# A change to a kernel

A Trainium2 kernel in raw Bass. Each change is traced through the code before it is run; then its result is given, and at the end why.

## The inputs

From the reference program:

~~~python
D_MODEL = 1024
BATCH = 1
SEQ = 256
DEPTH = 1
CONV_DIM = 512
CONV_WIDTH = 31
GLA_HEADS = 4
GLA_DK = 128
GLA_DV = 256
GLA_LOWRANK = 16
GLA_TAU = 16.0
GLA_CHUNK = 64
QK_DIM = GLA_HEADS * GLA_DK
V_DIM = GLA_HEADS * GLA_DV
N_BRANCH = 2
N_GROUPS = 4
EXPERTS_PER_GROUP = 8
N_EXPERTS = N_GROUPS * EXPERTS_PER_GROUP
TOP_K = 2
D_EXPERT = 512
EPS = 1e-6
N_MOD = 6
IN_SIZES = (2 * CONV_DIM, QK_DIM, QK_DIM, V_DIM, V_DIM, GLA_LOWRANK, N_BRANCH * D_MODEL)
IN_DIM = 2 * CONV_DIM + 2 * QK_DIM + 2 * V_DIM + GLA_LOWRANK + N_BRANCH * D_MODEL
DEPTH_2 = 2
D_MIX = D_MODEL
HEAD_DIM = 64
RWKV_WIDTH = D_MIX // 2
RWKV_HEADS = RWKV_WIDTH // HEAD_DIM
MOBA_WIDTH = D_MIX - RWKV_WIDTH
MOBA_HEADS = MOBA_WIDTH // HEAD_DIM
DECAY_LORA = 64
ICLR_LORA = 64
GATE_LORA = 128
RWKV_PROJ = 3 * RWKV_WIDTH + DECAY_LORA + ICLR_LORA + GATE_LORA
MOBA_PROJ = 3 * MOBA_WIDTH
D_PROJ = RWKV_PROJ + MOBA_PROJ
LNX_EPS = 64e-5
MOBA_BLOCK = 256
MOBA_TOPK = 3
MOBA_Q_CHUNK = 16
MEM_LEN = 256
def setup_inputs(seed=0):
    out = dict(first_inputs(seed))
    for name, value in second_inputs(seed + 1).items():
        if name != "x":
            out[name + "_2"] = value
    return out
def setup_inputs(seed=0):
    import zlib
    import numpy as np
    out = dict(_drawn_inputs(seed))
    spreads = {}
    factors = {'g_norm1': 3.083,
     'b_dw': 6.805,
     'g_conv_ln': 5.958,
     'b_conv_ln': 8.0,
     'b_conv_pw': 8.0,
     'b_a2': 8.0,
     'g_gla_norm': 5.902,
     'b_router_g': 8.0,
     'b_router_e': 8.0,
     'final_norm_g_2': 2.861,
     'ffn1_norm_g_2': 4.603,
     'mix_norm_g_2': 3.033,
     'rwkv_a0_2': 3.18,
     'rwkv_k_k_2': 4.798,
     'rwkv_k_a_2': 3.936,
     'rwkv_ln_g_2': 5.639,
     'rwkv_ln_b_2': 6.058,
     'xattn_norm_g_2': 8.0,
     'mem_norm_g_2': 8.0,
     'ffn2_norm_g_2': 5.871}
    for name, (base, spread) in spreads.items():
        noise = np.random.default_rng([zlib.crc32(name.encode()), seed]).standard_normal(out[name].shape)
        drawn = base * np.exp(spread * noise) if base else spread * noise
        out[name] = jnp.asarray(drawn.astype(out[name].dtype))
    for name, factor in factors.items():
        out[name] = (out[name] * factor).astype(out[name].dtype)
    return out
~~~

## The kernel

This version passes the check below. Parts that the changes do not touch are left out, as marked.

~~~python
import concourse.bass as bass
from concourse import mybir
import itertools
from contextlib import ExitStack
import numpy as np
F32 = mybir.dt.float32
ALU = mybir.AluOpType
ACT = mybir.ActivationFunctionType
AX = mybir.AxisListType
P = 128
SEQ = 256
D = 1024
KD = D // P
# ... lines 14 to 19 left out
GH, GDK, GDV, LOWRANK, TAU = 4, 128, 256, 16, 16.0
NG, EPG, NE, DE = 4, 8, 32, 512
DEPTH_2 = 2
W = 512
HD = 64
NH = 8
RB = 32
XH, XHD = 4, 256
D_FF = 2816
LNX_EPS = 64e-5
# ... lines 30 to 36 left out
HEADS = 11
# ... lines 38 to 41 left out
C_LEV = 1
C_LEVT = 7
C_LOWER = 8
# ... lines 45 to 70 left out
NDIST = 3 * P
# ... lines 72 to 111 left out
def build(nc, a, out):
    ctx = ExitStack()
    with ctx:
        def sem(name):
            return ctx.enter_context(nc.semaphore(name))
        def sb(name, shape, where=None):
            return (where or ctx).enter_context(nc.sbuf_tensor(name, [P] + shape, F32))
        bank = [ctx.enter_context(nc.psum_tensor(f"bank{n}", [P, 512], F32)) for n in range(8)]
        x = sb("x", [NT, D])
        xT = sb("xT", [KD, SEQ])
        xs = sb("xs", [NT, D])
# ... lines 123 to 128 stand in the diff
        eye = K[:, EYE, :]
        ones = K[:, ONES, :]
# ... lines 131 to 151 left out
        def flat(t):
            return t.rearrange("p a b -> p (a b)")
# ... lines 154 to 161 left out
            def sync(self, back=0):
                self.eng.wait_ge(self.s, self.base + self.n - back)
# ... lines 164 to 269 left out
        AT = sb("AT", [3, GH * P], mix)
# ... lines 271 to 317 left out
        proj_act = sem("proj_act")
        proj_dve = sem("proj_dve")
# ... lines 320 to 378 left out
        BY_DVE = [0, 1, 6, 7, 9, 10]
        BY_ACT = [g for g in range(G_N) if g not in BY_DVE]
# ... lines 381 to 396 left out
        pT = sb("pT", [14, SEQ], mix2)
        lw = sb("lw", [4, SEQ], mix2)
        cw = sb("cw", [4, SEQ], mix2)
        aT = sb("aT", [4, SEQ], mix2)
        kk = sb("kk", [4, SEQ], mix2)
        R2 = sb("R2", [4, P], mix2)
        KK2 = sb("KK2", [4, P], mix2)
        bon = sb("bon", [4, SEQ], mix2)
        gT = sb("gT", [4, SEQ], mix2)
        vt = sb("vt", [NT, W], mix2)
# ... lines 407 to 413 left out
        gm = sb("gm", [KD, SEQ], moba)
# ... lines 415 to 420 left out
        mats = ExitStack()
# ... lines 422 to 427 left out
        Lt = xs[:, 0, :].rearrange("p (c n) -> p c n", c=2)
        Loff = xs[:, 1, :].rearrange("p (c n) -> p c n", c=2)
        X = pT[:, 8:12, :].rearrange("p (c a) t -> p c (a t)", c=2)
# ... lines 431 to 436 left out
        U = lw[:, :, :].rearrange("p a b -> p (a b)").rearrange("p (c n) -> p c n", c=2)
# ... lines 438 to 440 left out
        kx = sb("kx", [KD, SEQ], xat)
# ... lines 442 to 449 left out
        bias_dram = nc.dram_tensor("bias_by_distance", (NH, P, NDIST), F32)
        up_full = {s: sem(f"up_full{s}") for s in (1, 3)}
        mem_loaded = sem("mem_loaded")
# ... lines 453 to 458 left out
        bias_loaded = sem("bias_loaded")
# ... lines 460 to 462 left out
        lora_act = sem("lora_act")
        heads_psum = sem("heads_psum")
        hid_g = sem("hid_g")
        kk_sq = sem("kk_sq")
        kk_ss = sem("kk_ss")
        kk_rs = sem("kk_rs")
# ... lines 469 to 471 left out
        fac_ready = sem("fac_ready")
# ... lines 473 to 477 left out
        at_t = sem("at_t")
# ... lines 479 to 481 left out
        mat_full = sem("mat_full")
        mat_dve = sem("mat_dve")
        mat_act = sem("mat_act")
        inv_init = sem("inv_init")
# ... lines 486 to 493 left out
        yy_psum = sem("yy_psum")
# ... lines 495 to 501 stand in the diff
        bonus_ready = sem("bonus_ready")
        ycat = sem("ycat")
        gm_ready = sem("gm_ready")
        kv_psum = sem("kv_psum")
        kv_act = sem("kv_act")
        k_stored = sem("k_stored")
        v_stored = sem("v_stored")
        kv_loaded = sem("kv_loaded")
# ... lines 510 to 531 left out
        def sync1(sp):
# ... lines 533 to 559 left out
            def expert_piece(e2, p):
# ... lines 561 to 564 left out
                else:
                    src = a["w2"][0, e2 + e].rearrange("(p k) n -> p k n", p=P)
                    sp.dma_start(down_rows(p), src[:, 2 * half:2 * half + 2, :]).then_inc(moe_full[p // 2], 16)
# ... lines 568 to 573 left out
            with sp.Fori(0, PAIRS - 1) as i:
                for p in range(PIECES):
                    if p % 2 == 0 and p < 8:
                        sp.wait_ge(hid_up, i * 4 + (p // 2 + 1))
                    elif p % 2 == 0:
# ... lines 579 to 588 stand in the diff
                st(nc.gpsimd.memset(one_each[32 * q:32 * q + 1, :], 1.0))
# ... lines 590 to 626 left out
        def tensor1(pe):
# ... lines 628 to 700 left out
            def level(l):
# ... lines 702 to 704 left out
                else:
                    pe.wait_ge(proj_dve, 4)
# ... lines 707 to 712 left out
                else:
                    for h in range(GH):
                        last = nc.tensor.matmul(bank[6][:, h * P:(h + 1) * P], k[:, h, 0:P], q[:, h, P:SEQ],
# ... lines 716 to 722 stand in the diff
                if l > 0:
# ... lines 724 to 901 left out
        def vector1(dve):
# ... lines 903 to 918 left out
            def ada_take(i):
                dve.wait_ge(ada_psum, i + 1)
                if i == 3:
                    nc.vector.tensor_copy(mcol[:, 0:2, :].rearrange("p a k -> p (a k)"),
                                          bank[5][:, 0:2 * KD]).then_inc(ada_taken, 1)
                elif 6 <= i < 10:
                    hs = slice((i % 2) * 64, (i % 2) * 64 + 64)
                    nc.vector.tensor_copy(mcol[hs, (i - 2) // 2, :], bank[5][hs, 0:KD]).then_inc(ada_taken, 1)
                else:
                    n = {4: 0, 5: 1, 10: 2, 11: 3}.get(i, i - 8)
                    r = rows[:, n // 2, (n % 2) * 512:(n % 2 + 1) * 512]
                    dve.wait_ge(rows_loaded, ROWS)
                    nc.vector.tensor_tensor(r, bank[5][:, :], r, ALU.add).then_inc(ada_taken, 1)
# ... lines 932 to 950 left out
            def convolve(n):
                for tap in itertools.islice(taps, n):
                    for k in range(4):
                        src = zpad[:, k, tap:tap + SEQ]
                        if tap == 0:
                            st(nc.vector.tensor_scalar(cz[:, k, :], src, wd[:, k, 0:1],
                                                       column(cols, C1, "b_dw")[:, k:k + 1], ALU.mult, ALU.add))
                            continue
                        st.sync(back=3)
                        ins = nc.vector.scalar_tensor_tensor(out=cz[:, k, :], in0=src, scalar=wd[:, k, tap:tap + 1],
                                                             in1=cz[:, k, :], op0=ALU.mult, op1=ALU.add)
                        if tap == CONV_WIDTH - 1 and k == 3:
                            ins.then_inc(conv_ready, 1)
                        else:
                            st(ins)
# ... lines 966 to 969 left out
            dve.wait_ge(pool_steps, FILLED)
            for p in range(2):
                dve.wait_ge(proj_full, G_A + p + 1)
                dve.wait_ge(proj_act, p + 1)
# ... lines 974 to 989 stand in the diff
                for c in range(2):
                    h = 2 * p + c
                    last = nc.vector.tensor_scalar(dec[:, h, :], bank[(G_DEC + p) % NB][:, c * SEQ:(c + 1) * SEQ],
# ... lines 993 to 1000 stand in the diff
            st.sync()
            for h in range(GH):
                st(nc.vector.tensor_tensor_scan(cum[:, h, :], ones256[:, :], dec[:, h, :], 0.0, ALU.mult, ALU.add))
# ... lines 1004 to 1508 left out
        MP, MP_DVE, MP_ACT = 13, 11, 2
        N_HEADS, N_LORA = 8, 8
        N_AT = NH + XH
        KAPPA = float(np.exp(-0.5))
        FB = NGRP
        MATS = [("KK", 0, "B", 0), ("B", 0, "KK", 0), ("KK", 1, "B", 1), ("B", 1, "KK", 1),
# ... lines 1515 to 1524 stand in the diff
            return t[:, 4 * e:4 * e + 4, :]
# ... lines 1526 to 1529 left out
        def heads4(t):
            return t.rearrange("p (h t) -> p h t", t=P)
        def sync2(sp):
            def load(s, src, k, n):
                sp.dma_start(slot_w(s, k, n), src).then_inc(w_full[s], 16)
# ... lines 1535 to 1615 left out
        def pool2(pool):
# ... lines 1617 to 1620 left out
            for l in range(DEPTH_2):
# ... lines 1622 to 1626 left out
                nc.gpsimd.tensor_tensor(gm[:, :, :], memT[:, :, :],
                                        column(lc, C2, "mem_g").unsqueeze(2).to_broadcast([P, KD, SEQ]),
                                        ALU.mult).then_inc(gm_ready, 1)
                norm_rstd(pool, l * 4 + 5)
                pool.wait_ge(kv_act, l * 8 + 4)
                pool.sem_inc(pool_passed, 1)
                pool.dma_start(k_dram.ap(), flat(k_out[:, :, :])).then_inc(k_stored, 16)
                pool.wait_ge(kv_act, l * 8 + 8)
                pool.sem_inc(pool_passed, 1)
                pool.dma_start(v_dram.ap(), flat(v_out[:, :, :])).then_inc(v_stored, 16)
                pool.wait_ge(k_stored, (l + 1) * 16)
                pool.wait_ge(v_stored, (l + 1) * 16)
                pool.wait_ge(ycat, l + 1)
                pool.sem_inc(pool_passed, 1)
                pool.dma_start(flat(kx[:, :, :]), k_dram.ap()).then_inc(kv_loaded, 16)
                pool.dma_start(flat(vx[:, :, :]), v_dram.ap()).then_inc(kv_loaded, 16)
                norm_rstd(pool, l * 4 + 6)
# ... lines 1644 to 1656 left out
        def tensor2(pe):
# ... lines 1658 to 1705 left out
            def project(l, m):
# ... lines 1707 to 1721 left out
                else:
                    t = m - 11
                    for part in range(2):
                        s = wait_piece2(pe, J_MIX + 5 + part, l)
                        w = slot_w(s, KD, 512)[:, :, 256:512] if part == 0 else slot_w(s, KD, 256)
                        for k in range(KD):
                            last = nc.tensor.matmul(b[:, part * 256:(part + 1) * 256], xT[:, k, t * P:(t + 1) * P],
                                                    w[:, k, :], start=(k == 0), stop=(k == KD - 1))
# ... lines 1730 to 1741 stand in the diff
                        ms_ = slice(m * P, (m + 1) * P)
                        if kind == 0:
                            last = nc.tensor.matmul(o, lora[0:64, ms_], pT[0:64, 12, :], start=True, stop=True)
                        elif kind == 1:
                            last = nc.tensor.matmul(o, lora[64:P, ms_], pT[64:P, 12, :], start=True, stop=True)
# ... lines 1747 to 1785 stand in the diff
                    if h >= 2:
# ... lines 1787 to 1791 left out
                def turned(h):
                    pe.wait_ge(at_p, l * N_AT + (h + 1))
                    if h >= 2:
                        pe.wait_ge(at_tc, l * N_AT + (h - 1))
# ... lines 1796 to 1798 left out
                    last.then_inc(at_t, 1)
                def values(h):
                    pe.wait_ge(at_tc, l * N_AT + (h + 1))
                    r = slice((h % 2) * 64, (h % 2) * 64 + 64)
                    o = bank[2 + h // 4][r, ((h // 2) % 2) * SEQ:((h // 2) % 2 + 1) * SEQ]
                    hs = slice(h * 64, (h + 1) * 64)
# ... lines 1805 to 1857 stand in the diff
                    for h in range(NH):
                        for r in (low, high):
                            last = nc.tensor.matmul(b[r, hcols(h)], lhs[r, ch, hcols(h)], rhs[r, ch, hcols(h)],
                                                    start=True, stop=True)
                    return last
                for n in range(1, 6):
                    q = l * N_INV + 2 * (n - 1)
                    for ch in range(2):
                        if n == 1:
                            pe.wait_ge(inv_init, l * 2 + ch + 1)
# ... lines 1868 to 1874 stand in the diff
                            pe.wait_ge(inv_ys, q - 2 + ch + 1)
                        blockwise(bank[2 * ch], Y, Pm, ch).then_inc(inv_x, 1)
                        blockwise(bank[2 * ch + 1], Pm, Y, ch).then_inc(inv_y, 1)
                vs = [slice((2 * (h % 4) + h // 4) * HD, (2 * (h % 4) + h // 4 + 1) * HD) for h in range(NH)]
                first, cross_, second = slice(0, P), slice(P, 2 * P), slice(2 * P, 3 * P)
                for ch in range(2):
                    pe.wait_ge(inv_xs, l * N_INV + 8 + ch + 1)
                    for h in range(NH):
# ... lines 1883 to 1889 stand in the diff
                                            start=True, stop=True)
# ... lines 1891 to 1964 left out
            def group_norm(l):
                for n in range(2):
                    pe.wait_ge(yy_taken, l * 2 + n + 1)
                    nc.tensor.matmul(bank[n][:, :], K[:, HEADS, :], flat(xT[:, 2 * n:2 * n + 2, :]),
                                     start=True, stop=True).then_inc(heads_psum, 1)
                mixer_out(l, 0, (4, 5, 6, 7))
                for n in range(2):
                    pe.wait_ge(gn_sq, l * 2 + (n + 1))
# ... lines 1973 to 1979 stand in the diff
                raw_transposes(pe, l * 4 + 6)
# ... lines 1981 to 2029 left out
            for l in range(DEPTH_2):
                raw_transposes(pe, l * 4 + 4)
                ffn(l, 0)
                raw_transposes(pe, l * 4 + 5)
# ... lines 2034 to 2041 stand in the diff
                raw_transposes(pe, l * 4 + 7)
                ffn(l, 1)
        def scalar2(act, st):
# ... lines 2045 to 2061 left out
            def mixer(l):
# ... lines 2063 to 2065 left out
                for k in range(4):
                    st(nc.scalar.activation(kk[:, k, :], pT[:, 4 + k, :], ACT.Copy,
                                            scale=column(lc, C2, "k_k")[:, k:k + 1]))
                st.sync()
                nc.scalar.activation(flat(cw[:, :, :]), flat(kk[:, :, :]), ACT.Square).then_inc(kk_sq, 1)
                act.wait_ge(shifted, l * 7 + 7)
                nc.scalar.activation(pT[0:64, 12, :], pT[0:64, 12, :], ACT.Tanh).then_inc(lo_ready, 1)
                nc.scalar.activation(pT[:, 13, :], pT[:, 13, :], ACT.Sigmoid).then_inc(lo_ready, 1)
                for m in range(11, 13):
# ... lines 2075 to 2084 stand in the diff
                    if kind < 2:
                        for c in range(2):
                            m = 2 * pair + c
                            last = nc.scalar.activation((lw, aT)[kind][:, m, :], bank[g][:, c * SEQ:(c + 1) * SEQ],
                                                        ACT.Sigmoid,
                                                        bias=column(lc, C2, ("w0", "a0")[kind])[:, m:m + 1])
                    else:
                        last = nc.scalar.activation(flat(gT[:, 2 * pair:2 * pair + 2, :]), bank[g][:, :], ACT.Copy)
# ... lines 2093 to 2099 stand in the diff
                nc.scalar.activation(E1, E1, ACT.Exp, scale=-KAPPA).then_inc(e_ready, 1)
                nc.scalar.activation(flat(lw[:, :, :]), flat(lw[:, :, :]), ACT.Exp, scale=-KAPPA).then_inc(e_ready, 1)
                nc.scalar.activation(small[:, 0:4], small[:, 0:4], ACT.Exp, scale=-KAPPA).then_inc(e_ready, 1)
                def expo(h):
                    act.wait_ge(at_max, l * N_AT + (h + 1))
                    o = 4 * (h % 2)
                    nc.scalar.activation(sm[:, h % 2, 0:P], sm[:, h % 2, 0:P], ACT.Exp,
                                         bias=small[:, 8 + o:9 + o], accum_out=small[:, 16 + o:17 + o])
                    nc.scalar.activation(sm[:, h % 2, P:384], sm[:, h % 2, P:384], ACT.Exp,
                                         bias=small[:, 9 + o:10 + o],
                                         accum_out=small[:, 17 + o:18 + o]).then_inc(at_e, 1)
                def take_kv(g):
                    act.wait_ge(kv_psum, l * 8 + (g + 1))
                    dst = flat(k_out[:, 2 * g:2 * g + 2, :]) if g < 4 else v_out[:, g % 2, (g // 2 - 2) * 512:
                                                                                 (g // 2 - 1) * 512]
                    nc.scalar.activation(dst, bank[g % 2][:, :], ACT.Copy).then_inc(kv_act, 1)
# ... lines 2116 to 2119 left out
                for h in range(NH):
                    if h + 1 < NH:
                        expo(h + 1)
                    act.wait_ge(at_t, l * N_AT + (h + 1))
# ... lines 2124 to 2141 stand in the diff
                low = slice(0, HD)
# ... lines 2143 to 2152 left out
                for n in range(2):
                    act.wait_ge(yy_psum, l * 2 + n + 1)
                    nc.scalar.activation(flat(xT[:, 2 * n:2 * n + 2, :]), bank[n][:, :], ACT.Copy).then_inc(yy_taken, 1)
                for n in range(2):
                    act.wait_ge(gn_xc, l * 2 + (n + 1))
# ... lines 2158 to 2166 stand in the diff
                                                scale=column(lc, C2, "ln_g")[:, k:k + 1],
                                                bias=column(lc, C2, "ln_b")[:, k:k + 1])
                    if k % 2:
                        last.then_inc(gn_aff, 1)
            def cross(l):
                gained_by_act(act, l * 4 + 6, column(lc, C2, "xattn_g"))
                for g in range(4):
                    act.wait_ge(xq_psum, l * 4 + (g + 1))
                    nc.scalar.activation(flat(qx[:, 2 * g:2 * g + 2, :]), bank[g][:, :], ACT.Copy,
                                         scale=XHD ** -0.5).then_inc(xq_act, 1)
# ... lines 2177 to 2209 left out
        def vector2(dve, st):
# ... lines 2211 to 2257 left out
            def mixer(l):
# ... lines 2259 to 2306 left out
                nc.vector.tensor_tensor(flat(lw[:, :, :]), E1, flat(lw[:, :, :]), ALU.subtract).then_inc(dec2_ready, 1)
# ... lines 2308 to 2314 left out
                for m in range(4):
                    last = nc.vector.scalar_tensor_tensor(out=cw[:, m, :], in0=pT[:, m, :],
                                                          scalar=column(lc, C2, "r_k")[:, m:m + 1],
# ... lines 2318 to 2325 stand in the diff
                st.sync()
# ... lines 2327 to 2337 left out
                def logits(h):
                    dve.wait_ge(at_s, l * N_AT + (h + 1))
                    b = bank[4 + h % 2]
                    o = 8 + 4 * (h % 2)
                    st(nc.vector.tensor_tensor(sm[:, h % 2, 0:P], b[:, 0:P], biasT[:, h, P:SEQ], ALU.add))
                    nc.vector.tensor_tensor(sm[:, h % 2, P:384], b[:, P:384], biasT[:, h, :],
                                            ALU.add).then_inc(mb_sb, 1)
                    dve.wait_ge(mb_sb, l * NH + (h + 1))
                    nc.vector.tensor_reduce(small[:, o:o + 1], sm[:, h % 2, 0:P], AX.X, ALU.max, negate=True)
                    nc.vector.tensor_reduce(small[:, o + 1:o + 2], sm[:, h % 2, P:384], AX.X, ALU.max,
                                            negate=True).then_inc(at_max, 1)
                def probs(h):
                    dve.wait_ge(at_e, l * N_AT + (h + 1))
                    o = 16 + 4 * (h % 2)
                    st(nc.vector.reciprocal(small[:, o + 2:o + 4], small[:, o:o + 2]))
                    st.sync()
                    st(nc.vector.tensor_scalar(sm[:, h % 2, 0:P], sm[:, h % 2, 0:P], small[:, o + 2:o + 3], None,
# ... lines 2355 to 2382 stand in the diff
                                                       ALU.mult)
                    if mask == C_LOWER:
                        r = slice(HD, P)
                        last = nc.vector.tensor_copy(eight(Loff, ch)[r, 4 * e:4 * e + 4, :], src[r, :, 0:HD])
                    last.then_inc(mat_dve, 1)
                def masked(idx):
# ... lines 2389 to 2410 stand in the diff
                        dve.wait_ge(inv_p, q + ch + 1)
                        nc.vector.tensor_tensor(eight(Pm, ch),
                                                bank[2 * ch][:, :].rearrange("p (h t) -> p h t", t=HD),
                                                blk(C_LEV + n), ALU.mult).then_inc(inv_pm, 1)
# ... lines 2415 to 2430 left out
                for n in range(2):
                    dve.wait_ge(heads_psum, l * N_HEADS + (n + 5))
                    t = flat(xT[:, 2 * n:2 * n + 2, :])
# ... lines 2434 to 2454 stand in the diff
                dve.wait_ge(rstd_ready, l * 4 + 7)
                def maxima(h):
                    dve.wait_ge(at_s, l * N_AT + (NH + h + 1))
# ... lines 2458 to 2464 left out
                def probs(h):
                    dve.wait_ge(at_e, l * N_AT + (NH + h + 1))
                    o = 4 * (h % 2)
                    st(nc.vector.reciprocal(xsm[:, 8 + o:10 + o], xsm[:, o + 2:o + 4]))
                    st.sync()
                    for t in range(NT):
                        s_ = sx[:, h % 2, t * SEQ:(t + 1) * SEQ]
                        last = nc.vector.tensor_scalar(s_, s_, xsm[:, 8 + o + t:9 + o + t], None, ALU.mult)
                    last.then_inc(at_p, 1)
# ... lines 2474 to 2528 left out
    parts = [first[n].reshape(P, KD) if n in ("sh2", "sc2", "g_norm2") else tiles(first[n]) for n in C1
             if n != "w_dw"]
# ... lines 2531 to 2568 left out
~~~

## The check

Each version is built for the chip and then run in the instruction-level simulator with its race detector on. The run must end, and the outputs must be finite and agree with the reference within bounds. A version can fail by a data race, a semaphore race, a deadlock, NaN or inf, wrong values, a read of memory that it has not written, or a refusal by the build. The simulator fills memory that was never written with NaN and refuses most reads of bytes that still belong to an earlier tile. The race detector takes semaphore waits and drains, with what follows from them, as order. Queue order serves between TensorE's matmuls and transposes, except in the row-tile case below; on another engine it does not order a compute instruction's write after an earlier compute instruction's read, whatever the distance. It also counts as data races, when nothing orders them, two engines on one PSUM bank and 32-partition quadrant, reads included; two matmuls from different row tiles of one tiling mode into one bank and quadrant; and two Pool instructions in which different Q7 cores both read or both write the same 16 partitions, the cores being counted from each operand's start partition. A wait on an engine's compute instruction covers its earlier compute instructions. Most reads of SBUF or PSUM bytes last written under another tensor's name are refused, padding included.

## Change 1, to the kernel above

~~~diff
--- before.py
+++ after.py
@@ -123,6 +123,7 @@
         ring = sb("ring", [SLOTS, SLOT])
         K = sb("K", [NCONST, P])
         neghalf = sb("neghalf", [8])
+        lnx_eps = sb("lnx_eps", [8])
         ss = sb("ss", [8])
         ms = sb("ms", [8])
         rstd = sb("rstd", [8])
@@ -495,7 +496,6 @@
         yy_taken = sem("yy_taken")
         gn_xc = sem("gn_xc")
         gn_sq = sem("gn_sq")
-        gn_var = sem("gn_var")
         gn_rs = sem("gn_rs")
         gn_norm = sem("gn_norm")
         gn_aff = sem("gn_aff")
@@ -579,10 +579,11 @@
                         sp.wait_ge(hid_down, i * 2 + ((p - 8) // 2 + 1))
                     expert_piece(i * 2 + 2, p)
         ROWS = 16 * 7
-        FILLED = 9
+        FILLED = 10
         def pool1(pool):
             st = Steps(pool, pool_steps)
             st(nc.gpsimd.memset(neghalf[:, :], -0.5))
+            st(nc.gpsimd.memset(lnx_eps[:, :], LNX_EPS))
             st(nc.gpsimd.memset(one_each[:, :], 0.0))
             st.sync()
             for q in range(4):
@@ -716,7 +717,7 @@
                                                 start=True, stop=True)
                 last.then_inc(att_psum, 1)
             after = {g: [] for g in range(G_N)}
-            for i, g in enumerate((1, 3, 5, 7, 10)):
+            for i, g in enumerate((1, 5, 6, 8, 10)):
                 after[g].append(("ada", 4 + i))
             for l in range(LEVELS):
                 after[LEVEL_AT[l]].append(("level", l))
@@ -974,16 +975,17 @@
                 nc.vector.tensor_tensor(zpad[:, 2 * p:2 * p + 2, CONV_WIDTH - 1:],
                                         bank[(G_A + p) % NB][:, :].rearrange("p (c t) -> p c t", c=2),
                                         cz[:, 2 * p:2 * p + 2, :], ALU.mult).then_inc(proj_dve, 1)
-                ada_take(4 + p)
             dve.wait_ge(proj_dve, 2)
             convolve(8)
+            ada_take(4)
             ada_sum(7)
+            ada_take(5)
             for p in range(2):
                 if p:
                     convolve(4)
                 dve.wait_ge(proj_full, G_K + p + 1)
                 nc.vector.tensor_copy(flat(kT[:, 2 * p:2 * p + 2, :]), bank[(G_K + p) % NB][:, :]).then_inc(proj_dve, 1)
-                ada_take(6 + p)
+            ada_take(6)
             ada_sum(8)
             for p in range(2):
                 dve.wait_ge(proj_full, G_DEC + p + 1)
@@ -993,8 +995,9 @@
                                                    column(cols, C1, "b_a2")[:, h:h + 1], None, ALU.add)
                 last.then_inc(proj_dve, 1)
             dve.wait_ge(proj_dve, 6)
+            ada_take(7)
+            convolve(3)
             ada_take(8)
-            convolve(3)
             dve.wait_ge(soft_ready, 1)
             st(nc.vector.scalar_tensor_tensor(out=flat(dec[:, :, :]), in0=flat(dec[:, :, :]), scalar=0.0,
                                               in1=flat(QS[:, 0, :, :]), op0=ALU.min, op1=ALU.subtract))
@@ -1515,10 +1518,15 @@
                 ("B", 0, "KK2", 0), ("K", 0, "KK2", 0), ("B", 0, "R2", 0), ("K", 0, "R2", 0),
                 ("K", 0, "KK", 0), ("K", 1, "KK", 1), ("B", 0, "R", 0), ("K", 0, "R", 0),
                 ("B", 1, "R", 1), ("K", 1, "R", 1)]
-        MAT_BANK = [0, 4, 2, 6] + [4, 6] * 5
+        MAT_BANK = [2, 3, 6, 3] + [4, 6] * 5
+        MAT_POS = [0, 2, 1, 3] + list(range(4, 14))
         N_MAT, N_MDVE, N_MACT, N_INV, N_U = 28, 20, 8, 10, 8
         def mats_by_dve(idx):
-            return 2 * idx + 2 if idx < 4 else 2 * (idx - 4) + 2
+            return 2 * MAT_POS[idx] + 2 if idx < 4 else 2 * (idx - 4) + 2
+        def mat_bank(idx, e):
+            return bank[MAT_BANK[idx] + (0 if idx in (1, 3) else e)]
+        def mat_done(l, idx, e):
+            return l * N_MAT + 2 * MAT_POS[idx] + e + 1
         def mats_by_act(idx):
             return 2 * (idx - 4) + 2
         def four(t, e):
@@ -1730,12 +1738,19 @@
                 last.then_inc(proj_full, 1)
                 if m == 0:
                     spread_rstd(pe, l * 4 + 5, bank[7])
+                if m == 11:
+                    pe.wait_ge(kk_sq, l + 1)
+                    pe.wait_ge(proj_dve, l * MP_DVE + (len(BY_DVE) + 8))
+                    for n in range(2):
+                        nc.tensor.matmul(bank[6 + n][:, :], K[:, HEADS, :], flat(cw[:, 2 * n:2 * n + 2, :]),
+                                         start=True, stop=True).then_inc(heads_psum, 1)
             def rwkv_operands(l):
                 pe.wait_ge(lo_ready, l * 2 + 2)
                 pe.wait_ge(proj_dve, l * MP_DVE + (len(BY_DVE) + MP_DVE))
-                pe.wait_ge(proj_act, l * MP_ACT + (len(BY_ACT) + MP_ACT))
                 for g in range(6):
                     kind, pair = g // 2, g % 2
+                    if g in (3, 4):
+                        pe.wait_ge(proj_act, l * MP_ACT + (len(BY_ACT) + g - 2))
                     for c in range(2):
                         m = 2 * pair + c
                         o = bank[g][:, c * SEQ:(c + 1) * SEQ]
@@ -1747,39 +1762,75 @@
                         else:
                             last = nc.tensor.matmul(o, gup[:, ms_], pT[:, 13, :], start=True, stop=True)
                     last.then_inc(lora_psum, 1)
-                pe.wait_ge(kk_sq, l + 1)
-                for n in range(2):
-                    nc.tensor.matmul(bank[6 + n][:, :], K[:, HEADS, :], flat(cw[:, 2 * n:2 * n + 2, :]),
-                                     start=True, stop=True).then_inc(heads_psum, 1)
-                pe.wait_ge(lora_act, l * N_LORA + 6)
+                pe.wait_ge(kk_ss, (l + 1) * 2)
                 for t in range(NT):
                     for m in range(4):
-                        last = nc.tensor.transpose(bank[2 + t][:, m * P:(m + 1) * P],
+                        last = nc.tensor.transpose(bank[6 + t][:, m * P:(m + 1) * P],
                                                    pT[:, 8 + m, t * P:(t + 1) * P], eye)
                     last.then_inc(lora_psum, 1)
-            def cross_kv(l, g):
-                if g >= 2:
-                    pe.wait_ge(kv_act, l * 8 + (g - 1))
+            def cross_kv(l, g, parts=(0, 1)):
+                if 0 in parts:
+                    if g < 2:
+                        pe.wait_ge(lora_act, l * N_LORA + (g + 1))
+                    else:
+                        pe.wait_ge(kv_act, l * 8 + (g - 1))
                 s = wait_piece2(pe, J_KV + g // 2, l)
                 w = slot_w(s, KD, 512)
                 if g >= 4:
                     t = g % 2
-                    for k in range(KD):
-                        last = nc.tensor.matmul(bank[g % 2][:, :], gm[:, k, t * P:(t + 1) * P], w[:, k, :],
-                                                start=(k == 0), stop=(k == KD - 1))
+                    for part in parts:
+                        for k in range(4 * part, 4 * part + 4):
+                            last = nc.tensor.matmul(bank[g % 2][:, :], gm[:, k, t * P:(t + 1) * P], w[:, k, :],
+                                                    start=(k == 0), stop=(k == KD - 1))
                 else:
                     for c in range(2):
                         m = 2 * (g % 2) + c
                         for k in range(KD):
                             last = nc.tensor.matmul(bank[g % 2][:, c * SEQ:(c + 1) * SEQ], w[:, k, m * P:(m + 1) * P],
                                                     gm[:, k, :], start=(k == 0), stop=(k == KD - 1))
-                last.then_inc(kv_psum, 1)
+                if 1 in parts:
+                    last.then_inc(kv_psum, 1)
             def bonus(l):
-                pe.wait_ge(kv_act, (l + 1) * 8)
                 pe.wait_ge(rk_ready, l + 1)
                 for n in range(2):
-                    nc.tensor.matmul(bank[n][:, :], K[:, HEADS, :], flat(cw[:, 2 * n:2 * n + 2, :]),
+                    nc.tensor.matmul(bank[6 + n][:, :], K[:, HEADS, :], flat(cw[:, 2 * n:2 * n + 2, :]),
                                      start=True, stop=True).then_inc(heads_psum, 1)
+            def mats(l, idx, es=(0, 1)):
+                c0, c1 = slice(0, P), slice(P, SEQ)
+                def f(name, m, c, rows_):
+                    if name == "R2":
+                        return R2[rows_, m, :]
+                    if name == "KK2":
+                        return KK2[rows_, m, :]
+                    t = {"B": aT, "KK": kk}.get(name)
+                    if t is not None:
+                        return t[rows_, m, c]
+                    return pT[rows_, m + (4 if name == "K" else 0), c]
+                if idx == 2:
+                    pe.wait_ge(bonus_ready, l + 1)
+                elif idx in (6, 7, 8, 9):
+                    pe.wait_ge(mat_act, l * N_MACT + mats_by_act(idx - 2))
+                elif idx >= 10:
+                    pe.wait_ge(mat_dve, l * N_MDVE + mats_by_dve(idx - 2))
+                lhs, lc_, rhs, rc_ = MATS[idx]
+                if idx in (1, 3):
+                    pe.wait_ge(mat_dve, l * N_MDVE + (idx + 3 + es[0]))
+                    for e in es:
+                        rows_ = slice(e * HD, (e + 1) * HD)
+                        for m in range(4):
+                            last = nc.tensor.matmul(mat_bank(idx, e)[:, m * P:(m + 1) * P],
+                                                    f(lhs, m, (c0, c1)[lc_], rows_), f(rhs, m, (c0, c1)[rc_], rows_),
+                                                    start=True, stop=True)
+                        last.then_inc(mat_full, 1)
+                    return
+                for m in range(4):
+                    for e in range(2):
+                        rows_ = slice(e * HD, (e + 1) * HD)
+                        last = nc.tensor.matmul(mat_bank(idx, e)[:, m * P:(m + 1) * P],
+                                                f(lhs, m, (c0, c1)[lc_], rows_), f(rhs, m, (c0, c1)[rc_], rows_),
+                                                start=True, stop=True)
+                        if m == 3:
+                            last.then_inc(mat_full, 1)
             def moba_attention(l):
                 def scores(h):
                     r = slice((h % 2) * 64, (h % 2) * 64 + 64)
@@ -1805,53 +1856,36 @@
                     nc.tensor.matmul(o, vm[:, 0, hs], pmT[:, h % 2, 0:SEQ], start=True, stop=False)
                     nc.tensor.matmul(o[:, P:SEQ], vm[:, 1, hs], pmT[:, h % 2, SEQ:384],
                                      start=False, stop=True).then_inc(at_o, 1)
-                pe.wait_ge(kk_ss, (l + 1) * 2)
                 pe.wait_ge(lora_act, (l + 1) * N_LORA)
                 scores(0)
                 scores(1)
-                pe.wait_ge(gm_ready, l + 1)
-                for g in range(4):
-                    cross_kv(l, g)
+                cross_kv(l, 1)
+                bonus(l)
+                cross_kv(l, 2)
+                pe.wait_ge(fac_ready, l + 1)
+                mats(l, 0)
+                mats(l, 2)
+                cross_kv(l, 3)
+                fill = {0: [(4, 0), (4, 1)], 1: [(5, 0)], 2: [(5, 1)], 3: [(6, 0)], 4: [(6, 1)], 5: [(7, 0)], 6: [(7, 1)]}
                 for h in range(NH):
+                    if h == 0:
+                        pe.wait_ge(mat_dve, l * N_MDVE + 4)
                     turned(h)
                     if h + 2 < NH:
                         scores(h + 2)
+                    if h == 4:
+                        pe.wait_ge(mat_dve, l * N_MDVE + 8)
                     values(h)
+                    for g, part in fill.get(h, ()):
+                        cross_kv(l, g, (part,))
                     if h < 4:
-                        cross_kv(l, 4 + h)
+                        mats(l, 1 + 2 * (h // 2), (h % 2,))
             def rwkv_heads(l):
-                c0, c1 = slice(0, P), slice(P, SEQ)
                 low, high = slice(0, HD), slice(HD, P)
-                def f(name, m, c, rows_):
-                    if name == "R2":
-                        return R2[rows_, m, :]
-                    if name == "KK2":
-                        return KK2[rows_, m, :]
-                    t = {"B": aT, "KK": kk}.get(name)
-                    if t is not None:
-                        return t[rows_, m, c]
-                    return pT[rows_, m + (4 if name == "K" else 0), c]
-                def mats(idx):
-                    if idx in (6, 7, 8, 9):
-                        pe.wait_ge(mat_act, l * N_MACT + mats_by_act(idx - 2))
-                    elif idx >= 4:
-                        pe.wait_ge(mat_dve, l * N_MDVE + mats_by_dve({4: 1, 5: 3}.get(idx, idx - 2)))
-                    lhs, lc_, rhs, rc_ = MATS[idx]
-                    for m in range(4):
-                        for e in range(2):
-                            rows_ = (low, high)[e]
-                            last = nc.tensor.matmul(bank[MAT_BANK[idx] + e][:, m * P:(m + 1) * P],
-                                                    f(lhs, m, (c0, c1)[lc_], rows_), f(rhs, m, (c0, c1)[rc_], rows_),
-                                                    start=True, stop=True)
-                            if m == 3:
-                                last.then_inc(mat_full, 1)
-                pe.wait_ge(fac_ready, l + 1)
-                pe.wait_ge(k_stored, (l + 1) * 16)
-                pe.wait_ge(v_stored, (l + 1) * 16)
+                for idx in range(4, 8):
+                    mats(l, idx)
                 pe.wait_ge(mb_oc, (l + 1) * 2)
-                pe.wait_ge(bonus_ready, l + 1)
-                for idx in range(8):
-                    mats(idx)
+                pe.wait_ge(kv_act, (l + 1) * 8)
                 def hcols(h):
                     return slice(h * HD, (h + 1) * HD)
                 def blockwise(b, lhs, rhs, ch):
@@ -1868,7 +1902,7 @@
                         else:
                             pe.wait_ge(inv_xs, q - 2 + ch + 1)
                         blockwise(bank[2 * ch], Lt, X, ch).then_inc(inv_p, 1)
-                    mats(7 + n)
+                    mats(l, 7 + n)
                     for ch in range(2):
                         pe.wait_ge(inv_pm, q + ch + 1)
                         if n > 1:
@@ -1883,7 +1917,7 @@
                         last = nc.tensor.matmul(bank[2 * ch][low, hcols(h)], Loff[high, ch, hcols(h)],
                                                 X[high, ch, hcols(h)], start=True, stop=True)
                     last.then_inc(u_psum, 1)
-                mats(13)
+                mats(l, 13)
                 pe.wait_ge(mat_dve, l * N_MDVE + mats_by_dve(12))
                 for h in range(NH):
                     last = nc.tensor.matmul(bank[4][:, hcols(h)], Luk[:, h, first], vt[:, 0, vs[h]],
@@ -1973,7 +2007,7 @@
                     nc.tensor.matmul(bank[2 + n][:, :], K[:, HEADS, :], xs[:, 0, n * 512:(n + 1) * 512],
                                      start=True, stop=True).then_inc(heads_psum, 1)
                 mixer_out(l, 1, (4, 5, 6, 7))
-                pe.wait_ge(ycat, l + 1)
+                pe.wait_ge(ycat, (l + 1) * 2)
                 mixer_out(l, 0, (0, 1, 2, 3))
                 mixer_out(l, 1, (0, 1, 2, 3))
             def cross_attention(l):
@@ -2034,8 +2068,9 @@
                 for m in range(MP):
                     project(l, m)
                 rwkv_operands(l)
+                pe.wait_ge(gm_ready, l + 1)
+                cross_kv(l, 0)
                 moba_attention(l)
-                bonus(l)
                 rwkv_heads(l)
                 group_norm(l)
                 cross_attention(l)
@@ -2075,10 +2110,16 @@
                     act.wait_ge(proj_full, l * MP + (G_N + m + 1))
                     nc.scalar.activation(vm[:, m - 11, :], bank[m % 8][:, :], ACT.Copy,
                                          scale=rstd[:, m - 11:m - 10]).then_inc(proj_act, 1)
-                for n in range(2):
-                    act.wait_ge(kk_ss, l * 2 + (n + 1))
-                    t = flat(bon[:, 2 * n:2 * n + 2, :])
-                    nc.scalar.activation(t, t, ACT.Sqrt).then_inc(kk_rs, 1)
+                    if m == 12:
+                        continue
+                    for n in range(2):
+                        act.wait_ge(kk_ss, l * 2 + (n + 1))
+                        t = flat(bon[:, 2 * n:2 * n + 2, :])
+                        st(nc.scalar.activation(t, t, ACT.Ln))
+                    st.sync()
+                    for n in range(2):
+                        t = flat(bon[:, 2 * n:2 * n + 2, :])
+                        nc.scalar.activation(t, t, ACT.Exp, scale=-0.5).then_inc(kk_rs, 1)
                 for g in range(6):
                     act.wait_ge(lora_psum, l * N_LORA + (g + 1))
                     kind, pair = g // 2, g % 2
@@ -2093,7 +2134,7 @@
                     last.then_inc(lora_act, 1)
                 for t in range(NT):
                     act.wait_ge(lora_psum, l * N_LORA + (t + 7))
-                    nc.scalar.activation(vt[:, t, :], bank[2 + t][:, :], ACT.Copy).then_inc(lora_act, 1)
+                    nc.scalar.activation(vt[:, t, :], bank[6 + t][:, :], ACT.Copy).then_inc(lora_act, 1)
                 act.wait_ge(dec2_ready, l + 1)
                 nc.scalar.activation(E3, E1, ACT.Exp, scale=KAPPA).then_inc(e_ready, 1)
                 act.wait_ge(e_ready, l * 4 + 1)
@@ -2124,18 +2165,20 @@
                     if h >= 2:
                         act.wait_ge(at_o, l * N_AT + (h - 1))
                     nc.scalar.activation(pmT[:, h % 2, :], bank[6 + h % 2][:, 0:384], ACT.Copy).then_inc(at_tc, 1)
-                    if 1 <= h <= 4:
-                        take_kv(3 + h)
+                    if h % 2:
+                        take_kv(4 + h // 2)
                     if h % 4 == 3:
                         act.wait_ge(at_o, l * N_AT + (h + 1))
                         m = 4 + 2 * (h // 4)
                         nc.scalar.activation(flat(xT[:, m:m + 2, :]), bank[2 + h // 4][:, :],
                                              ACT.Copy).then_inc(mb_oc, 1)
+                act.wait_ge(k_stored, (l + 1) * 16)
+                act.wait_ge(v_stored, (l + 1) * 16)
                 for idx in range(4, 8):
                     for e in range(2):
-                        act.wait_ge(mat_full, l * N_MAT + 2 * idx + e + 1)
+                        act.wait_ge(mat_full, mat_done(l, idx, e))
                         dst = four(Noff, e) if idx == 4 else four((Luk, Mrb, Mrk)[idx - 5], e)[:, :, P:2 * P]
-                        nc.scalar.activation(dst, heads4(bank[MAT_BANK[idx] + e][:, :]), ACT.Copy).then_inc(mat_act, 1)
+                        nc.scalar.activation(dst, heads4(mat_bank(idx, e)[:, :]), ACT.Copy).then_inc(mat_act, 1)
                 def take_u(nth, dst, src, scale=1.0):
                     act.wait_ge(u_psum, l * N_U + nth)
                     nc.scalar.activation(dst, src, ACT.Copy, scale=scale).then_inc(u_taken, 1)
@@ -2158,9 +2201,13 @@
                     nc.scalar.activation(xs[:, 0, n * 512:(n + 1) * 512], flat(xT[:, 2 * n:2 * n + 2, :]),
                                          ACT.Square).then_inc(gn_sq, 1)
                 for n in range(2):
-                    act.wait_ge(gn_var, l * 2 + (n + 1))
+                    act.wait_ge(heads_psum, l * N_HEADS + (n + 7))
+                    st(nc.scalar.activation(xs[:, 1, n * 512:(n + 1) * 512], bank[2 + n][:, :], ACT.Ln,
+                                            scale=1.0 / HD, bias=lnx_eps[:, 0:1]))
+                st.sync()
+                for n in range(2):
                     t = xs[:, 1, n * 512:(n + 1) * 512]
-                    nc.scalar.activation(t, t, ACT.Sqrt).then_inc(gn_rs, 1)
+                    nc.scalar.activation(t, t, ACT.Exp, scale=-0.5).then_inc(gn_rs, 1)
                 for k in range(4):
                     act.wait_ge(gn_norm, l * 2 + (k // 2 + 1))
                     last = nc.scalar.activation(xT[:, k, :], xT[:, k, :], ACT.Identity,
@@ -2318,8 +2365,6 @@
                                                           in1=pT[:, 4 + m, :], op0=ALU.mult, op1=ALU.mult)
                 last.then_inc(rk_ready, 1)
                 dve.wait_ge(kk_rs, l * 2 + 2)
-                st(nc.vector.reciprocal(flat(bon[:, :, :]), flat(bon[:, :, :])))
-                st.sync()
                 st(nc.vector.tensor_tensor(kk[:, :, :], kk[:, :, :], bon[:, :, :], ALU.mult))
                 st.sync()
                 st(nc.vector.tensor_tensor(aT[:, :, :], kk[:, :, :], aT[:, :, :], ALU.mult))
@@ -2355,28 +2400,15 @@
                                                ALU.mult))
                     nc.vector.tensor_scalar(sm[:, h % 2, P:384], sm[:, h % 2, P:384], small[:, o + 3:o + 4], None,
                                             ALU.mult).then_inc(at_p, 1)
-                dve.wait_ge(bias_loaded, 16)
-                logits(0)
-                for h in range(NH):
-                    if h + 1 < NH:
-                        if h >= 1:
-                            dve.wait_ge(at_t, l * N_AT + h)
-                        logits(h + 1)
-                    probs(h)
-                for n in range(2):
-                    dve.wait_ge(heads_psum, l * N_HEADS + (n + 3))
-                    last = nc.vector.tensor_tensor(flat(bon[:, 2 * n:2 * n + 2, :]), bank[n][:, :],
-                                                   flat(pT[:, 8 + 2 * n:10 + 2 * n, :]), ALU.mult)
-                last.then_inc(bonus_ready, 1)
                 def blk(n):
                     return blocks[:, n, :].unsqueeze(1).to_broadcast([P, NH, HD])
                 def eight(t, ch):
                     return t[:, ch, :].rearrange("p (h t) -> p h t", t=HD)
                 def diagonal(idx, e, dst, mask):
                     ch = idx // 2
-                    src = heads4(bank[MAT_BANK[idx] + e][:, :])
+                    src = heads4(mat_bank(idx, e)[:, :])
                     d = eight(dst, ch)
-                    dve.wait_ge(mat_full, l * N_MAT + 2 * idx + e + 1)
+                    dve.wait_ge(mat_full, mat_done(l, idx, e))
                     for r, c in ((slice(0, HD), slice(0, HD)), (slice(HD, P), slice(HD, P))):
                         last = nc.vector.tensor_tensor(d[r, 4 * e:4 * e + 4, :], src[r, :, c],
                                                        blocks[r, mask, :].unsqueeze(1).to_broadcast([HD, 4, HD]),
@@ -2389,22 +2421,42 @@
                     dst, at, mask = {8: (Luk, 0, UPPER), 9: (Luk, 2, UPPER), 10: (Mrb, 0, UPPER_EQ),
                                      11: (Mrk, 0, UPPER_EQ), 12: (Mrb, 2, UPPER_EQ), 13: (Mrk, 2, UPPER_EQ)}[idx]
                     for e in range(2):
-                        dve.wait_ge(mat_full, l * N_MAT + 2 * idx + e + 1)
+                        dve.wait_ge(mat_full, mat_done(l, idx, e))
                         nc.vector.tensor_tensor(four(dst, e)[:, :, at * P:(at + 1) * P],
-                                                heads4(bank[MAT_BANK[idx] + e][:, :]),
+                                                heads4(mat_bank(idx, e)[:, :]),
                                                 K[:, mask, :].unsqueeze(1).to_broadcast([P, 4, P]),
                                                 ALU.mult).then_inc(mat_dve, 1)
-                dve.wait_ge(mem_loaded, 64)
-                for ch in range(2):
-                    for e in range(2):
-                        diagonal(2 * ch, e, Lt, C_LOWER)
-                    for e in range(2):
-                        diagonal(2 * ch + 1, e, X, C_LEV)
-                    dve.wait_ge(mat_dve, l * N_MDVE + 4 * ch + 4)
+                def inverse_start(ch):
+                    dve.wait_ge(mat_dve, l * N_MDVE + 2 * ch + 6)
                     st(nc.vector.tensor_tensor(eight(Y, ch), eight(Lt, ch), blk(C_LEVT), ALU.mult))
                     st(nc.vector.tensor_tensor(eight(X, ch), blk(C_EYE), eight(X, ch), ALU.subtract))
                     st.sync()
                     nc.vector.tensor_tensor(eight(Y, ch), blk(C_EYE), eight(Y, ch), ALU.subtract).then_inc(inv_init, 1)
+                dve.wait_ge(bias_loaded, 16)
+                dve.wait_ge(mem_loaded, 64)
+                logits(0)
+                for h in range(NH):
+                    if 1 <= h <= 4:
+                        ch, e = (h - 1) // 2, (h - 1) % 2
+                        diagonal(2 * ch + 1, e, X, C_LEV)
+                        if e == 1:
+                            inverse_start(ch)
+                    if h + 1 < NH:
+                        if h >= 1:
+                            dve.wait_ge(at_t, l * N_AT + h)
+                        logits(h + 1)
+                    probs(h)
+                    if h == 0:
+                        for n in range(2):
+                            dve.wait_ge(heads_psum, l * N_HEADS + (n + 3))
+                            last = nc.vector.tensor_tensor(flat(bon[:, 2 * n:2 * n + 2, :]), bank[6 + n][:, :],
+                                                           flat(pT[:, 8 + 2 * n:10 + 2 * n, :]), ALU.mult)
+                        last.then_inc(bonus_ready, 1)
+                        dve.wait_ge(fac_ready, l + 1)
+                        dve.wait_ge(bonus_ready, l + 1)
+                        for ch in range(2):
+                            for e in range(2):
+                                diagonal(2 * ch, e, Lt, C_LOWER)
                 for n in range(1, 6):
                     q = l * N_INV + 2 * (n - 1)
                     for ch in range(2):
@@ -2434,21 +2486,15 @@
                     nc.vector.scalar_tensor_tensor(out=t, in0=bank[n][:, :], scalar=-1.0 / HD, in1=t,
                                                    op0=ALU.mult, op1=ALU.add).then_inc(gn_xc, 1)
                 for n in range(2):
-                    dve.wait_ge(heads_psum, l * N_HEADS + (n + 7))
-                    nc.vector.tensor_scalar(xs[:, 1, n * 512:(n + 1) * 512], bank[2 + n][:, :], 1.0 / HD, LNX_EPS,
-                                            ALU.mult, ALU.add).then_inc(gn_var, 1)
-                for n in range(2):
                     dve.wait_ge(gn_rs, l * 2 + (n + 1))
                     t = flat(xT[:, 2 * n:2 * n + 2, :])
-                    st(nc.vector.reciprocal(xs[:, 1, n * 512:(n + 1) * 512], xs[:, 1, n * 512:(n + 1) * 512]))
-                    st.sync()
                     nc.vector.tensor_tensor(t, t, xs[:, 1, n * 512:(n + 1) * 512], ALU.mult).then_inc(gn_norm, 1)
                 for n in range(2):
                     dve.wait_ge(gn_aff, l * 2 + (n + 1))
-                    st(nc.vector.tensor_tensor(xT[:, 2 * n:2 * n + 2, :], xT[:, 2 * n:2 * n + 2, :],
-                                               bon[:, 2 * n:2 * n + 2, :], ALU.add))
-                st.sync()
-                nc.vector.tensor_tensor(xT[:, 0:4, :], xT[:, 0:4, :], gT[:, :, :], ALU.mult).then_inc(ycat, 1)
+                    t = xT[:, 2 * n:2 * n + 2, :]
+                    st(nc.vector.tensor_tensor(t, t, bon[:, 2 * n:2 * n + 2, :], ALU.add))
+                    st.sync()
+                    nc.vector.tensor_tensor(t, t, gT[:, 2 * n:2 * n + 2, :], ALU.mult).then_inc(ycat, 1)
                 add_tokens(4, out_psum, l * 8 + 4, l * 4 + 5)
             def cross(l):
                 gained_by_dve(dve, l * 4 + 6, column(lc, C2, "xattn_g"))
~~~

### Trace

1. The hunks, in order.
 - `lnx_eps` [8] is added to SBUF, `gn_var` is removed, and `FILLED` goes from 9 to 10 with one Pool memset.
 - The first program's `after` table and the DVE `ada_take` places move (bank 5).
 - `MAT_BANK`, `MAT_POS`, `mat_bank` and `mat_done` renumber the matrix work.
 - The kk head sums move into `project(11)` (banks 6, 7), and the value transposes and `bonus` go to banks 6, 7.
 - `cross_kv` gains `parts`; `mats` 0 to 3 move into `moba_attention`.
 - `ycat` is waited for at `(l + 1) * 2` on PE.
 - ACT uses Ln/Exp in place of Sqrt, and takes over the `k_stored` and `v_stored` waits.
 - DVE interleaves `diagonal` and `inverse_start` with attention, loses two reciprocals, and increments `ycat` once per half.

2. `lnx_eps`: is it filled before ACT reads it as a bias? The memset is the second of now ten counted Pool steps, and `dve.wait_ge(pool_steps, FILLED)` requires all ten. The ACT read is in the second program, behind `heads_psum` work descended from that DVE wait. 32 bytes per partition is small growth. Closed.

3. First program: can the later `ada_take` places deadlock? ada 5 now follows g=5 and needs ada 4 taken, which DVE does after `convolve(8)`. ada 6 follows g=6 and needs take 5, which precedes the K copies. g=7 then issues, and `ada_take(6)` follows both K copies. ada 7 follows g=8 and needs only take 6. ada 8 follows g=10 and needs take 7, which comes after both decay copies (`BY_DVE` lists 9 and 10). No cycle appears in the printed order.

4. The kk sums: banks 6 and 7 held m=6 and m=7. `proj_dve ... + 8` covers m=0 to 7, and `kk_sq` covers `cw`. The transposes into 6, 7 wait for both `kk_ss`. lora g=3 and g=4 reuse the banks of m=11 and m=12, with `proj_act` at +1 and +2. These counts agree.

5. Does the Ln/Exp pair race? Both Ln halves are stepped, `st.sync()` follows, then Exp with -0.5 gives the reciprocal root in place. DVE's reciprocals are gone on both sides. In the group norm, `n + 7` is the seventh and eighth `heads_psum` of the layer (kk 2, bonus 2, means 2, squares 2). Consistent.

6. Matrix counts. PE issues idx 0, 2, 1, 3, so `mat_full` for idx 2 is 3, 4 and for idx 1 is 5, 6. `mat_done` with position 2 for idx 1 gives 5, 6. DVE takes them in the same order, so `mat_dve` is 4 after idx 0 and 2, 6 after idx 1, 8 after idx 3. `inverse_start` waits for 6, then 8.

7. Bank 3 is reused for each e of idx 1 and 3. The waits are 4, 5, 6, 7, each the take before. Bank 2 is freed at 4 before `values(0)`; bank 3 at 8 before `values(4)`. Banks 6, 7 (idx 2) are free at 4 before `turned(0)`. No conflict.

8. Is the interleaving deadlocked? DVE at h=0 does logits 0, 1 and probs 0, then waits for bonus; PE issues bonus before `turned(0)`. DVE at h=1 needs idx 1 e=0, which PE issued at the end of its h=0. PE at h=1 then needs `at_p` 2, reached after that take. Middle trip: PE at h=3 issues `cross_kv(6)` behind `kv_act` 5, which ACT gives at h=1. At h=5, g=7 needs `kv_act` 6, given by ACT at h=3. Last: ACT takes g=7 at h=7, and PE finished it at h=6. It progresses.

9. The stored waits: PE no longer waits for `k_stored`. ACT waits before writing `Noff` and `Luk`; `mats` 8 waits on `mat_act` from those writes, so DVE's `masked(8)` is behind them too. `Y`, now written during attention, has its definition left out, so its overlap with `k_out` cannot be judged.

10. `ycat`. The old DVE line incremented it once per layer, after the whole `gT` product. The new loop ends each half with `ALU.mult).then_inc(ycat, 1)`, so values are 1, 2 in layer 0 and 3, 4 in layer 1. PE's wait became `(l + 1) * 2`. Is there another waiter? Yes: `pool2` still has `pool.wait_ge(ycat, l + 1)`, which no hunk touches, ahead of `pool.dma_start(flat(kx[:, :, :]), k_dram.ap())` and the `vx` load.

11. Run it. Layer 0: the wait for 1 passes after half 0, while DVE still has half 1 to add (`bon[2:4]`) and multiply (`gT[2:4]`). Layer 1: the wait for 2 was already met at the end of layer 0. Pool's remaining gates there are `kv_act` 16 and `k_stored`, `v_stored` at 32. `kv_act` reaches 16 when ACT takes g=7 at h=7 of attention. So the loads of `kx` and `vx` may be issued before the inverse, the heads, the group norm and the gate of layer 1.

12. Does that touch live bytes? `kx` lives in stack `xat`, apart from `mix2`, `moba` and `mats`; the lines opening `xat`, `mix2` and `moba`, and those closing the stacks, are left out. The old wait's place, after the very end of the mixer, points to `xat` reusing mixer memory (`bon`, `gT`, or the `Luk`/`Mrb` group). `k_stored` does not stand in for it, since it is already required separately. Pool's later `norm_rstd` comes after the loads. The Trainium skill's DMA page says a DMA has only its semaphore waits as order; queue position gives nothing against DVE or PE. So with any such overlap the DMA writes and the mixer's accesses are unordered, and in layer 1 the whole rest of the mixer is exposed.

13. Could it turn up as another class? A DMA that lands early under the name `kx` would make a later mixer read refused, or give wrong values. The unordered pair itself is what the detector names, so a data race ranks first. A semaphore race is unlikely, because all `ycat` increments come from DVE in order.

14. Forecast: the rest of the rescheduling balances. The stale Pool wait `ycat, l + 1` against two increments per layer is expected to fail as a data race between the `kx`/`vx` loads and the mixer's buffers. The remaining doubt is the unseen layout of `xat`.

Verdict before the run: it fails with a data race (chance of passing: 10 in 100).

### Result

The version failed with a data race.

~~~text
RaceCondition: Single-core race (core 0)
READ(pT) without proper synchronization with prior op WRITE(kx) that updates kv_loaded to 48, but this READ only waited on kv_loaded >= 32. The prior op is SDMA packets on SWDGE queue 0 (qPoolDynamic) engines 0,1,2,3,4,5,6,7,8,9,10,11,12,13,14,15 (#27 on engine 0).
Prior Instruction I-764 :  PL DMACopy out=[dt.float32@kx_set:[[2048, 128], [1, 2048]]] in=[dt.float32@cross_keys_set:[[2048, 128], [1, 2048]]] queue=qPoolDynamic mode=Copy oob_is_err=True cce_op=AluOpType.bypass single_packet=False ant_dge_precooked=False  update:S[kv_loaded]+=16
Current Instruction I-5054 :  PE Matmult wait:S[inv_init]>=3 out=[dt.float32@bank0_set:[[512, 64], [1, 64]]] in=[dt.float32@pT_set+2048:[[3584, 64], [1, 64]], dt.float32@xs_set:[[2048, 64], [1, 64]]] start_tensor_calc=True stop_tensor_calc=True tile_size=(64, 64) tile_position=(0, 0) 
~~~

## Trying a fix

Steps 10 and 11 found this. `kv_loaded` 48 is layer 1's `kx` load, let through by `pool.wait_ge(ycat, l + 1)`. The matmul behind `inv_init` 3, layer 1's first, reads `pT`, covered only to 32. Pool's wait must count both halves.

~~~diff
--- before.py
+++ after.py
@@ -1645,5 +1645,5 @@
                 pool.wait_ge(k_stored, (l + 1) * 16)
                 pool.wait_ge(v_stored, (l + 1) * 16)
-                pool.wait_ge(ycat, l + 1)
+                pool.wait_ge(ycat, (l + 1) * 2)
                 pool.sem_inc(pool_passed, 1)
                 pool.dma_start(flat(kx[:, :, :]), k_dram.ap()).then_inc(kv_loaded, 16)
~~~

Pool now waits for 2 in layer 0 and 4 in layer 1, the last gate product of each mixer, as before the change. DVE needs neither `kx` nor `vx` to reach those increments, so no cycle arises. The reported read is in layer 1, so layer 0's attention and inverse ran without a report. What remains is a second fault later in layer 1, or values from the Ln and Exp pair; both look unlikely. Chance of passing: 88 in 100.

The patched version passed the check.

The run confirms the cause and the one-line patch; the patched version was not run on a chip. The patch cures the fault: Pool's wait again covers the layer's last gate product. It gives up only the early issue of the `kx` and `vx` loads, which was the fault, and keeps every hunk of the change. No other printed wait on `ycat` needs mending. The other hunks passed together and were not tested one by one.

## Why change 1 failed

Against the compute engines a DMA is ordered only by waits and drains, with what follows from them, so a load into memory that they used before needs such an order behind their last use of those bytes. Before the change, one `ycat` increment per layer made `l + 1` mean the end of that layer's gate, after the inverse had used `X`, which is `pT[:, 8:12, :]`. A chip could be harmed too: nothing holds the load off live mixer bytes.

The trace in hindsight. The forecast was right. Steps 10 and 11 decided it, and they hold.

Step 12's overlap rested on left-out lines. Its guess, "(`bon`, `gT`, or the `Luk`/`Mrb` group)", did not list the victim reported, `pT`, which is also in `mix2`. The message settles that `kx` shares bytes with the mixer. The step also puts the old wait "after the very end of the mixer"; it stood after the last gate product, and the output projection of the first four tiles and `add_tokens` still follow that. Its sentence that a DMA has only its semaphore waits as order leaves out drains against the engines; between DMAs, a later packet's write in one ring also comes after an earlier packet's read.

Step 9's open doubt about `Y` and `k_out` raised no report in the patched version. In layer 0 the wait for 1, passed before half 1, raised no report. The patched version has neither early wait.

To carry over. When a semaphore's increments per layer change, find every wait on it on every engine and recompute each threshold for the first and last layer; a stale wait guarding a DMA into reused memory can already be met from the layer before.
